# A change to a kernel

A Trainium2 kernel in raw Bass. Each change is traced through the code before it is run; then its result is given, and at the end why.

## The inputs

From the reference program:

~~~python
D_MODEL = 1024
BATCH = 1
SEQ = 512
DEPTH = 2
DEC_BATCH = 1
DEC_SEQ = 32
PAST_LEN = 512
CHUNK = 64
EPS = 1e-6
N_AB = (DEPTH + 1) // 2
N_C = DEPTH // 2
H_A = D_MODEL // 256
DK_A = 128
DV_A = 128
CONV_W = 4
A_QK = H_A * DK_A
A_V = H_A * DV_A
CONV_DIM = 2 * A_QK + A_V
H_B = D_MODEL // 256
HD_B = 128
B_W = H_B * HD_B
FOX_QBLK = 128
HQ_C = D_MODEL // 64
HKV_C = HQ_C // 4
G_C = HQ_C // HKV_C
HD_C = 64
WINDOW = 128
NB_C = WINDOW // CHUNK
H_X = 4
HD_X = 128
MEM_LEN = 256
D_FF = 4 * D_MODEL
AB_IN = CONV_DIM + A_V + 2 * H_A + 3 * B_W + H_B
AB_MIX = A_V + B_W
C_IN = (HQ_C + 2 * HKV_C) * HD_C
C_MIX = HQ_C * HD_C
kernel_name = 'hybrid_stream_gdn_fox_swa_step'
~~~

The reference program's inputs, by name, type and shape:

~~~text
x_prompt: float32 [1, 512, 1024]
mem_prompt: float32 [1, 256, 1024]
x_sample: float32 [1, 32, 1024]
state_gdn: float32 [1, 1, 4, 128, 128]
state_gdn_conv: float32 [1, 1, 3, 1536]
cache_fox_k: float32 [1, 1, 512, 4, 128]
cache_fox_v: float32 [1, 1, 512, 4, 128]
cache_fox_logf: float32 [1, 1, 512, 4]
cache_swa_k: float32 [1, 1, 128, 4, 64]
cache_swa_v: float32 [1, 1, 128, 4, 64]
cache_mem_k: float32 [2, 1, 256, 4, 128]
cache_mem_v: float32 [2, 1, 256, 4, 128]
g_mix: float32 [2, 1024]
w_in_ab: float32 [1, 1024, 3596]
conv_w_a: float32 [1, 4, 1536]
a_log_a: float32 [1, 4]
dt_bias_a: float32 [1, 4]
onorm_g_a: float32 [1, 128]
f_bias_b: float32 [1, 4]
w_out_ab: float32 [1, 1024, 1024]
w_in_c: float32 [1, 1024, 1536]
sinks_c: float32 [1, 16]
w_out_c: float32 [1, 1024, 1024]
g_mem: float32 [2, 1024]
w_xkv: float32 [2, 1024, 1024]
g_cross: float32 [2, 1024]
w_xq: float32 [2, 1024, 512]
w_xo: float32 [2, 512, 1024]
g_mlp: float32 [2, 1024]
w_up: float32 [2, 1024, 4096]
w_down: float32 [2, 4096, 1024]
g_final: float32 [1024]
~~~

## The kernel

This version passes the check below. Parts that the changes do not touch are left out, as marked.

~~~python
import concourse.bass as bass
from concourse import mybir
from contextlib import ExitStack
def build_program(nc, t):
    f32, f32r = mybir.dt.float32, mybir.dt.float32r
    ALU, ACT, AX = mybir.AluOpType, mybir.ActivationFunctionType, mybir.AxisListType
    D = t["x_prompt"].shape[2]
    NPT = t["x_prompt"].shape[1]
    NS = t["x_sample"].shape[1]
    N = NPT + NS
    HALF = N // 2
    KT = D // 128
    H = t["state_gdn"].shape[2]
    HD = 128
    NCONV = t["state_gdn_conv"].shape[3] // 128
    CW = t["conv_w_a"].shape[1]
    PAD = CW - 1
    CH = 64
    PAST = t["cache_fox_k"].shape[2]
    WIN = t["cache_swa_k"].shape[2]
# ... lines 21 to 24 left out
    NB = DFF // D
    TT = NPT // 128
    NTOK = TT + 1
    EPS = 1e-6
    BIG = 1e30
    TOK = [(j, 128 * j, 128) for j in range(TT)] + [(TT, NPT, NS)]
    UPAD = PAD + NPT + PAD + NS
    GATES = 3 * H
    LIN = {}
# ... lines 34 to 55 left out
    with ctx:
        def sem(name):
            return ctx.enter_context(nc.semaphore(name))
        cursor = [(nc.sbuf_base + 31) // 32 * 32]
        def place(name, shape, dt=f32, at=None):
            size = 4
            for n in shape[1:]:
                size *= n
            size = (size + 31) // 32 * 32
            if at is None:
                at = cursor[0]
                cursor[0] += size
            return nc.alloc_sbuf_tensor_at(name, shape, dt, offset=at)
# ... lines 69 to 71 left out
        xl_at = cursor[0]
# ... lines 73 to 81 left out
        ident = place("ident", [128, 128])
        ones = place("ones", [128, 128])
# ... lines 84 to 90 stand in the diff
        diag_mask = place("diag_mask", [128, 128])
        dist_p = place("dist_p", [128, 256])
        dist_s = place("dist_s", [NS, WIN + NS])
        NROW = 9 * KT + CW * NCONV + 1
# ... lines 95 to 97 left out
        eps_col = place("eps_col", [128, 1])
# ... lines 99 to 106 left out
        ARENA = cursor[0]
        peak = [ARENA]
        def arena(*parts):
            out, at = [], ARENA
# ... lines 111 to 122 left out
        (ua, z, vb_f, kb_f, qb_f, vb_n, Sb0, nF, PT0) = arena(
            ("ua", [128, NCONV, UPAD]), ("z", [128, H, N]),
            ("vb_f", [128, H, N]), ("kb_f", [128, H, N]), ("qb_f", [128, H, N]),
            ("vb_n", [128, NTOK, H * HD]), ("Sb0", [128, 2, N]), ("nF", [128, H, N]),
            ("PT0", [128, 2, 5 * 128]))
# ... lines 128 to 134 left out
        at = ARENA + 4 * (NCONV * UPAD + H * N)
        at = (at + 31) // 32 * 32
# ... lines 137 to 149 left out
        Gb = more("Gb", [128, NTOK, GATES])
# ... lines 151 to 153 left out
        def gbuf(name, shape):
            b = place(name, shape, f32, at=gat[0])
            size = 4
            for n in shape[1:]:
                size *= n
# ... lines 159 to 172 stand in the diff
            ("kc_rows", [128, HKV * HDC]), ("vc_rows", [128, HKV * HDC]), ("kcT", [128, 2, WIN]),
            ("SbC", [128, 2, N]), ("PTC", [128, 2, 5 * 128]))
# ... lines 175 to 184 left out
        LP = ctx.enter_context(nc.psum_tensor("LP", [128, 4, 512], f32))
        MP = ctx.enter_context(nc.psum_tensor("MP", [128, 4, 512], f32))
# ... lines 187 to 201 left out
        sq_ready, sq_used, xh_ready, xs_ready = sem("sq_ready"), sem("sq_used"), sem("xh_ready"), sem("xs_ready")
        stat_done, rstd_ready = sem("stat_done"), sem("rstd_ready")
        act_step, dve_step, pe_step = sem("act_step"), sem("dve_step"), sem("pe_step")
        stored = sem("stored")
        relu_ready, hh_ready, hsq_ready, h_ready, down_mul = (sem("relu_ready"), sem("hh_ready"),
                                                              sem("hsq_ready"), sem("h_ready"), sem("down_mul"))
        gate_pe, gate_act, gate_dve = sem("gate_pe"), sem("gate_act"), sem("gate_dve")
        conv_act, conv_dve, conv_pe = sem("conv_act"), sem("conv_dve"), sem("conv_pe")
        turn_pe, turn_act = sem("turn_pe"), sem("turn_act")
# ... lines 211 to 217 stand in the diff
        cc_loaded, cc_pe, cc_act = sem("cc_loaded"), sem("cc_pe"), sem("cc_act")
        y_pe, y_act, y_dve = sem("y_pe"), sem("y_act"), sem("y_dve")
        arena_free = sem("arena_free")
        rows_pe, rows_act = sem("rows_pe"), sem("rows_act")
        head_sq, head_sum, head_ln, head_exp, head_mul = (sem("head_sq"), sem("head_sum"), sem("head_ln"),
                                                          sem("head_exp"), sem("head_mul"))
        head_y, head_hi = sem("head_y"), sem("head_hi")
        gate_in, vpast_in = sem("gate_in"), sem("vpast_in")
        kpast_in = [sem(f"kpast_in{s}") for s in range(2)]
        s_zero, low_done = sem("s_zero"), sem("low_done")
        UNITS, GROUP = [], {}
# ... lines 229 to 234 left out
        def fox_units(sample):
            out = []
            for h in range(H):
                hd = slice(h * HD, (h + 1) * HD)
                for j, a, P in (TOK[TT:] if sample else TOK[:TT]):
# ... lines 240 to 246 left out
                    out.append(unit(kind="fox", h=h, P=P, q=[qb_f[:, h, a:a + P]], keys=[keys], scale=HD ** -0.5,
                                    S=Sb0, PT=PT0, v=v, D=HD, hi=xh[o], lo=xl[o]))
            return out
        def cross_units():
            out = []
            for h in range(0, H, 2):
                for j, a, P in TOK:
# ... lines 254 to 258 left out
                    out.append(unit(kind="cross", h=h, P=P, q=[q_x[:, g, a:a + P] for g in (h, h + 1)],
                                    keys=[[(kT[:, g, :], MEM)] for g in (h, h + 1)], scale=HD ** -0.5,
                                    S=SbX, PT=PTX, v=vv, D=HD, hi=xh[o], lo=xl[o]))
            return out
        def swa_units():
            out = []
            for h in [4 * g + e for g in range(HQ // 4) for e in range(2)]:
# ... lines 266 to 269 left out
                for j, a, P in TOK:
# ... lines 271 to 281 left out
                    out.append(unit(kind="swa", h=h, P=P, dist=dist,
                                    q=[q_c[o:o + 64, (g // 8) * 4 + g % 4, a:a + P] for g in (h, h + 2)],
                                    keys=[keys, keys], scale=1.0, S=SbC, PT=PTC, v=vv, D=HDC, hi=xh[oo], lo=xl[oo]))
            return out
        group("fox_p", fox_units(False))
        group("fox_s", fox_units(True))
        group("cross0", cross_units())
        group("swa", swa_units())
        group("cross1", cross_units())
# ... lines 291 to 303 stand in the diff
            l = int(name[-1]) if name[-1].isdigit() else 0
            if name in ("in_a", "in_b", "in_c", "mem0", "mem1", "xq0", "xq1", "out0", "out1"):
# ... lines 306 to 314 left out
        def _(sp):
# ... lines 316 to 403 left out
            sp.wait_ge(stored, 16 * STORES_TOTAL)
        @block.gpsimd
        def _(pool):
            n = [0]
            def step(inst):
                inst.then_inc(mask_done, 1)
# ... lines 410 to 416 stand in the diff
            step(pool.memset(chunk_rows[:, :, :], 0.0))
            for c in range(2):
                step(pool.memset(chunk_rows[64 * c:64 * c + 64, c, :], 1.0))
            def select(m, pattern, base, mult, op, fill):
                step(pool.affine_select(out=m, in_=m, pattern=pattern, base=base, channel_multiplier=mult,
                                        compare_op=op, fill=fill))
# ... lines 423 to 433 stand in the diff
                step(pool.memset(part, 1.0))
            for n_, s in enumerate(LEVELS):
                part = level[:, n_, :].rearrange("p (b r c) -> p b r c", r=2, c=s)[:, :, 1, :]
                select(part, [[-2 * s, 64 // s], [0, s]], 0, 1, ALU.is_ge, 0.0)
            step(pool.iota(dist_p[:, :], [[-1, 256]], base=128, channel_multiplier=1,
                           allow_small_or_imprecise_dtypes=True))
            step(pool.iota(dist_s[:, :], [[-1, WIN + NS]], base=WIN, channel_multiplier=1,
# ... lines 441 to 453 left out
        def _(pe):
# ... lines 455 to 496 left out
            def attention(name):
                u0, count = GROUP[name]
                def scores(u):
                    U = UNITS[u]
                    if u >= 2:
                        pe.wait_ge(ex_ready, u - 1)
                    for g in range(U["G"]):
                        at = g * U["nk"]
                        for kT, n in U["keys"][g]:
                            mm = pe.matmul(LP[0:U["P"], 2 * (u % 2) + at // 512, at % 512:at % 512 + n], U["q"][g],
                                           kT, start=True, stop=True, skip_group_check=True)
                            at += n
                    mm.then_inc(sc_ready, 1)
                def turn(u):
                    U = UNITS[u]
                    P, G_ = U["P"], U["G"]
# ... lines 513 to 515 left out
                    for g in range(G_):
                        at = g * U["nk"]
# ... lines 518 to 523 left out
                def values(u):
                    U = UNITS[u]
                    P, G_, last = U["P"], U["G"], len(U["v"]) - 1
                    pe.wait_ge(pt_ready, u + 1)
                    if u >= 2:
                        pe.wait_ge(ol_ready, u - 1)
                    shared = len(U["v"][0][1]) < G_
                    for g in range(1 if shared else G_):
                        w = (G_ if shared else 1) * P
                        for c, (n, v) in enumerate(U["v"]):
                            at = (c * G_ + g) * P
                            mm = pe.matmul(MP[0:U["D"], 2 + u % 2, g * P:g * P + w], v[g],
# ... lines 536 to 546 stand in the diff
            pe.wait_ge(par_loaded, 16 * 16)
            pe.transpose(MP[:, 0, 0:NROW], par_rows[:, :], ident[0:NROW, 0:NROW])
            pe.transpose(MP[:, 1, 0:PAD * NCONV], conv_rows[:, :], ident[0:PAD * NCONV, 0:PAD * NCONV]
                         ).then_inc(param_turned, 1)
            pe.wait_ge(x_loaded, 16 * NTOK)
# ... lines 552 to 628 left out
            def head_sums(first, count):
                for f in range(first, first + count):
# ... lines 631 to 633 left out
                    for half, (a, b) in enumerate(TOKENS):
                        mm = pe.matmul(LP[:, 2 * (f % 2) + half, 0:HALF], ones[:, :], sq[:, f % 2, a:b],
# ... lines 636 to 639 left out
            pe.transpose(MP[0:2 * NCONV * PAD, 0, 0:128], conv_new[:, :, :, :].rearrange("p a i f -> p (a i f)"),
                         ident[:, :]).then_inc(conv_pe, 1)
# ... lines 642 to 739 stand in the diff
                product(f"out{l}", XS, None)
# ... lines 741 to 815 left out
        def _(act):
            n = [0]
            def step(inst):
                inst.then_inc(act_step, 1)
                n[0] += 1
            def settled():
                act.wait_ge(act_step, n[0])
            def store(dst, src):
                act.dma_start(dst, src).then_inc(stored, 16)
                STORES[0] += 1
# ... lines 826 to 855 left out
            def attention(name):
# ... lines 857 to 870 left out
                def pt(u):
                    U = UNITS[u]
# ... lines 873 to 882 left out
                def high(u):
                    U = UNITS[u]
# ... lines 885 to 969 left out
            for f in range(2 * H + 1):
                if f < 2 * H:
                    head_square(f, ua[:, f, 0:N])
# ... lines 973 to 975 left out
            act.copy(conv_newT[:, :], MP[0:2 * NCONV * PAD, 0, 0:128]).then_inc(conv_act, 1)
            act.wait_ge(conv_act, 2 + NCONV + 1)
# ... lines 978 to 1019 stand in the diff
                if 1 <= h <= H:
                    head_rstd(2 * H + h - 1, 1.0 / HD)
                if h >= 2:
                    act.wait_ge(head_y, h - 1)
                    act.copy(xh[:, h - 2, :], o_a[:, h - 2, :]).then_inc(head_hi, 1)
            def layer_end(l):
                product(f"out{l}")
                act.wait_ge(stored, 16 * STORES[0])
# ... lines 1028 to 1116 left out
        def _(dve):
            n = [0]
            def step(inst):
                inst.then_inc(dve_step, 1)
                n[0] += 1
                return n[0]
            def after(count):
                dve.wait_ge(dve_step, count)
            def settled():
                after(n[0])
# ... lines 1127 to 1155 left out
            def attention(name):
# ... lines 1157 to 1170 left out
                        dve.tensor_scalar(nm[0:P, s, :], nm[0:P, s, :], U["scale"], None, ALU.mult
                                          ).then_inc(nm_ready, 1)
# ... lines 1173 to 1200 left out
                def normed(u):
                    U = UNITS[u]
# ... lines 1203 to 1215 left out
                def low(u):
                    U = UNITS[u]
# ... lines 1218 to 1301 left out
            for f in range(NCONV):
# ... lines 1303 to 1305 left out
                for i in range(CW):
                    if i == 0:
                        dve.tensor_scalar(b, ua[:, f, 0:NPT], conv_w(0, f), None, ALU.mult)
                        inst = dve.tensor_scalar(e, ua[:, f, PAD + NPT:PAD + NPT + NS], conv_w(0, f), None, ALU.mult)
                    else:
# ... lines 1311 to 1313 left out
                        inst = dve.scalar_tensor_tensor(out=e, in0=ua[:, f, PAD + NPT + i:PAD + NPT + i + NS],
                                                        scalar=conv_w(i, f), in1=e, op0=ALU.mult, op1=ALU.add)
                    inst.then_inc(conv_dve, 1)
            for f in range(2 * H):
                dve.wait_ge(head_exp, f + 1)
                dve.scalar_tensor_tensor(out=ua[:, f, 0:N], in0=ua[:, f, 0:N], scalar=HD ** -0.5 if f < H else 1.0,
# ... lines 1320 to 1405 stand in the diff
                    dve.wait_ge(head_exp, f + 1)
                    dve.scalar_tensor_tensor(out=o_a[:, h, :], in0=o_a[:, h, :], scalar=column(ONORM),
# ... lines 1408 to 1410 left out
                    dve.tensor_tensor(o_a[:, h, :], o_a[:, h, :], z[:, h, :], ALU.mult).then_inc(head_y, 1)
# ... lines 1412 to 1415 left out
            def layer_end(l):
                residual_product(f"out{l}")
                dve.wait_ge(mem_act, (KT + 1) * l + 1)
                for c in range(MEM // 128):
                    inst = dve.tensor_scalar(m_rows[:, c, :], m_rows[:, c, :], mem_rs[:, c:c + 1], None, ALU.mult)
# ... lines 1421 to 1427 left out
                _, t0, panels, tpp = LIN[f"mem{l}"]
# ... lines 1429 to 1507 left out
    _, np_, d = s["x_prompt"]
    ns = s["x_sample"][1]
    _, _, h, dk, dv = s["state_gdn"]
    cw, cdim = s["state_gdn_conv"][2:]
    win, hkv, hdc = s["cache_swa_k"][2:]
    depth, _, mem, hx, hdx = s["cache_mem_k"]
# ... lines 1514 to 1526 left out
~~~

## The check

Each version is built for the chip and then run in the instruction-level simulator with its race detector on. The run must end, and the outputs must be finite and agree with the reference within bounds. A version can fail by a data race, a semaphore race, a deadlock, NaN or inf, wrong values, a read of memory that it has not written, or a refusal by the build. The simulator fills memory that was never written with NaN and refuses most reads of bytes that still belong to an earlier tile.

## Change 1, to the kernel above

~~~diff
--- before.py
+++ after.py
@@ -84,7 +84,7 @@
         upper = place("upper", [128, NPT])
         chunk_upper = place("chunk_upper", [128, 128])
         chunk_later = place("chunk_later", [128, 128])
-        chunk_strict = place("chunk_strict", [128, 128])
+        chunk_mask = place("chunk_mask", [128, 128])
         chunk_rows = place("chunk_rows", [128, 2, 128])
         LEVELS = [1, 2, 4, 8, 16, 32]
         level = place("level", [128, len(LEVELS), 128])
@@ -159,14 +159,16 @@
             gat[0] += (size + 31) // 32 * 32
             return b
         o_a = gbuf("o_a", [128, H, N])
-        dec, LT, AT, Tm, TmT, Xm, BT, kn, vbt, kbe, kd, um, wT, qe, vnew, S, brow = [
-            gbuf(n, [128, H, 128]) for n in
-            ("dec", "LT", "AT", "Tm", "TmT", "Xm", "BT", "kn", "vbt", "kbe", "kd", "um", "wT", "qe", "vnew", "S", "brow")]
-        gsm = gbuf("gsm", [128, 16])
-        eg = gbuf("eg", [128, 2, H])
-        conv_new = gbuf("conv_new", [128, 2, PAD, NCONV])
-        conv_newT = gbuf("conv_newT", [2 * NCONV * PAD, 128])
+        LT, Tm, TmT, Xm, BT, kn, vbt, kbe, vnew = [
+            gbuf(n, [128, H, 128]) for n in ("LT", "Tm", "TmT", "Xm", "BT", "kn", "vbt", "kbe", "vnew")]
+        dec = Xm
+        AT, um, wT, qe, kd = [gbuf(n, [128, 2, H, 128]) for n in ("AT", "um", "wT", "qe", "kd")]
+        S = gbuf("S", [128, 3, H, 128])
+        gsm = gbuf("gsm", [128, 2, 16])
+        eg = gbuf("eg", [128, 2, 2, H])
         assert gat[0] <= gates_at + 4 * 2 * 5 * 128
+        conv_new = place("conv_new", [128, 2, PAD, NCONV], at=xl_at)
+        conv_newT = place("conv_newT", [2 * NCONV * PAD, 128], at=xl_at + 1024)
         (q_c, k_c, v_c, v_cn, kc_out, kc_rows, vc_rows, kcT, SbC, PTC) = arena(
             ("q_c", [128, 8, N]), ("k_c", [128, 2, N]), ("v_c", [128, 2, N]),
             ("v_cn", [128, NTOK, HKV * HDC]), ("kc_out", [128, 2, HKV * HDC]),
@@ -211,7 +213,9 @@
         sc_ready, nm_ready, ex_ready, p_ready = sem("sc_ready"), sem("nm_ready"), sem("ex_ready"), sem("p_ready")
         tr_ready, pt_ready, o_ready, oh_ready, ol_ready = (sem("tr_ready"), sem("pt_ready"), sem("o_ready"),
                                                            sem("oh_ready"), sem("ol_ready"))
-        gd_pe, gd_act, gd_dve = sem("gd_pe"), sem("gd_act"), sem("gd_dve")
+        inv_pe, inv_act, inv_dve = [[sem(f"inv_{e}{half}") for half in range(2)] for e in ("pe", "act", "dve")]
+        rec_pe, rec_act, rec_dve = sem("rec_pe"), sem("rec_act"), sem("rec_dve")
+        row_pe, row_act, row_dve = sem("row_pe"), sem("row_act"), sem("row_dve")
         s_loaded = sem("s_loaded")
         mem_loaded, mem_act, mem_dve, mem_pe = sem("mem_loaded"), sem("mem_act"), sem("mem_dve"), sem("mem_pe")
         cx_loaded, cx_pe, cx_act = sem("cx_loaded"), sem("cx_pe"), sem("cx_act")
@@ -291,13 +295,31 @@
         def out_bank(U, u):
             bank = MP[0:U["D"], 2 + u % 2, 0:U["P"] * U["G"]]
             return bank.rearrange("p (g n) -> p g n", g=U["G"]) if U["G"] > 1 else bank
-        PE_GD = ["gram", "turns"] + [f"{w}{s}" for s in LEVELS[1:] for w in ("bx", "delta")] \
-            + ["uw", "ws0", "o0", "ws1", "o1"]
-        ACT_GD = ["exps", "dec", "kn", "t_copy"] + [f"x{s}" for s in LEVELS[1:]] + ["wT", "ov"]
-        DVE_GD = ["rows", "lt", "tt1", "mul"] + [f"{w}{s}" for s in LEVELS[1:] for w in ("b", "t")] \
-            + ["u", "vn0", "s0", "vn1", "s1"]
-        def at_step(steps, name, j):
+        SIZES = LEVELS[1:]
+        INV = {"pe": ["gram", "turns"] + [f"{w}{s}" for s in SIZES for w in ("x", "delta")] + ["uw"],
+               "act": ["gram", "turns"] + [f"x{s}" for s in SIZES] + ["uw"],
+               "dve": ["gram", "turns"] + [f"delta{s}" for s in SIZES]}
+        REC = {"pe": ["ws0", "ds0", "o0", "ws1", "ds1", "o1"], "dve": ["ws0", "ds0", "ws1", "ds1"]}
+        def count_of(steps, name, j):
             return j * len(steps) + steps.index(name) + 1
+        def delta_order(j):
+            main = []
+            if j < NTOK:
+                main = [("rows",), (0, "gram"), (1, "gram"), (0, "turns"), (1, "turns"), (0, "x2"), (0, "delta2"),
+                        (1, "x2")]
+                for s in SIZES[1:]:
+                    main += [(0, f"x{s}"), (1, f"delta{s // 2}"), (0, f"delta{s}"), (1, f"x{s}")]
+                main += [(1, f"delta{SIZES[-1]}"), (0, "uw"), (1, "uw")]
+            rec = []
+            if j:
+                nch = 2 if TOK[j - 1][2] == 128 else 1
+                rec = [("rec", f"{w}{c}") for c in range(nch) for w in ("ws", "ds", "o")]
+            out = []
+            for i in range(max(len(main), 1)):
+                out += main[i:i + 1]
+                if i >= 2 and (i - 2) % 4 == 0 or not main:
+                    out, rec = out + rec[:1], rec[1:]
+            return out + rec
         STORES = [0]
         block = ctx.enter_context(nc.Block())
         def loads_of(name):
@@ -410,7 +432,7 @@
                 n[0] += 1
                 pool.wait_ge(mask_done, n[0])
             for m, v in ((ident, 0.0), (ones, 1.0), (upper, 1.0), (chunk_upper, 1.0), (chunk_later, 1.0),
-                         (chunk_strict, 1.0), (diag_mask, 0.0), (eps_col, EPS), (dist_p, 0.0), (dist_s, 0.0)):
+                         (chunk_mask, 0.0), (diag_mask, 0.0), (eps_col, EPS), (dist_p, 0.0), (dist_s, 0.0)):
                 step(pool.memset(m[:, :], v))
             step(pool.memset(level[:, :, :], 0.0))
             step(pool.memset(G[:, :, :], 0.0))
@@ -423,11 +445,11 @@
             select(ident[:, :], [[-1, 128]], 0, 1, ALU.not_equal, 1.0)
             select(upper[:, :], [[1, NPT]], 0, -1, ALU.is_ge, 0.0)
             select(chunk_upper[:, :], [[1, 128]], 0, -1, ALU.is_ge, 0.0)
-            select(chunk_strict[:, :], [[1, 128]], -1, -1, ALU.is_ge, 0.0)
+            select(chunk_mask[:, :], [[1, 128]], 0, -1, ALU.is_ge, -BIG)
             select(chunk_later[:, :], [[-1, 128]], -1, 1, ALU.is_ge, 0.0)
             select(diag_mask[:, :], [[-1, 128]], 0, 1, ALU.is_ge, -BIG)
-            for m in (chunk_upper, chunk_strict):
-                select(m[0:64, 64:128], [[0, 64]], -1, 0, ALU.is_ge, 0.0)
+            for m, v in ((chunk_upper, 0.0), (chunk_mask, -BIG)):
+                select(m[0:64, 64:128], [[0, 64]], -1, 0, ALU.is_ge, v)
             select(chunk_later[64:128, 0:64], [[0, 64]], -1, 0, ALU.is_ge, 0.0)
             for n_, s in enumerate(LEVELS):
                 part = level[:, n_, :].rearrange("p (b r c) -> p b r c", r=2, c=s)[:, :, 1, :]
@@ -536,11 +558,11 @@
                                            U["PT"][0:n, u % 2, at:at + w], start=(c == 0), stop=(c == last),
                                            skip_group_check=True)
                     mm.then_inc(o_ready, 1)
-                for i in range(count + 3):
+                for i in range(-1, count + 3):
+                    if i + 1 < count:
+                        scores(u0 + i + 1)
                     if 2 <= i < count + 2:
                         turn(u0 + i - 2)
-                    if i < count:
-                        scores(u0 + i)
                     if i >= 3:
                         values(u0 + i - 3)
             pe.wait_ge(mask_done, MASKS)
@@ -642,98 +664,119 @@
             pe.wait_ge(head_mul, 2 * H)
             pe.wait_ge(conv_act, 2 + NCONV + 1)
             pe.wait_ge(gate_act, 7)
-            def delta(j, a, P):
+            def rows(j):
+                _, a, P = TOK[j]
                 nch = 2 if P == 128 else 1
-                def done(mm, name):
-                    mm.then_inc(gd_pe, 1)
-                def dv(name, jj=j):
-                    pe.wait_ge(gd_dve, at_step(DVE_GD, name, jj))
-                def ac(name, jj=j):
-                    pe.wait_ge(gd_act, at_step(ACT_GD, name, jj))
                 if j:
-                    dv("s1", j - 1)
-                    ac("ov", j - 1)
+                    pe.wait_ge(row_act, j)
+                if j >= 2:
+                    pe.wait_ge(rec_dve, count_of(REC["dve"], "ds1", j - 2))
+                    pe.wait_ge(rec_act, j - 1)
                 for h in range(H):
-                    g = Gb[0:P, j, H + h:H + h + 1].to_broadcast([P, 128])
-                    be = Gb[0:P, j, h:h + 1].to_broadcast([P, 128])
-                    kT, qT = ua[:, H + h, a:a + P], ua[:, h, a:a + P]
-                    pe.matmul(LP[:, 0, h * P:h * P + P], g, chunk_upper[0:P, 0:P], start=True, stop=True,
-                              skip_group_check=True)
-                    pe.matmul(LP[:, 1, h * P:h * P + P], be, ident[0:P, 0:P], start=True, stop=True,
-                              skip_group_check=True)
-                    pe.matmul(LP[0:P, 2, h * P:h * P + P], kT, kT, start=True, stop=True, skip_group_check=True)
-                    pe.matmul(LP[0:P, 3, h * P:h * P + P], kT, qT, start=True, stop=True, skip_group_check=True)
+                    pe.matmul(MP[:, 0, h * P:h * P + P], Gb[0:P, j, H + h:H + h + 1].to_broadcast([P, 128]),
+                              chunk_upper[0:P, 0:P], start=True, stop=True, skip_group_check=True)
                 g4 = Gb[0:P, j, H:2 * H]
-                pe.matmul(MP[0:P, 0, 0:4], chunk_upper[0:P, 0:P], g4, start=True, stop=True, skip_group_check=True)
-                mm = pe.matmul(MP[0:P, 0, 4:8], chunk_later[0:P, 0:P], g4, start=True, stop=True,
-                               skip_group_check=True)
-                C = P // nch
+                pe.matmul(MP[0:P, 3, 0:4], chunk_upper[0:P, 0:P], g4, start=True, stop=True, skip_group_check=True)
+                pe.matmul(MP[0:P, 3, 4:8], chunk_later[0:P, 0:P], g4, start=True, stop=True, skip_group_check=True)
                 for c in range(nch):
-                    mm = pe.matmul(MP[:, 0, 8 + 4 * c:12 + 4 * c], chunk_rows[0:P, c, :], g4,
+                    mm = pe.matmul(MP[:, 3, 8 + 4 * c:12 + 4 * c], chunk_rows[0:P, c, :], g4,
                                    start=True, stop=True, skip_group_check=True)
-                done(mm, "gram")
-                dv("tt1")
-                for h in range(H):
-                    pe.transpose(MP[0:P, 1, 128 * h:128 * h + 128], ua[:, H + h, a:a + P], ident[:, :])
-                    pe.transpose(MP[0:P, 2, 128 * h:128 * h + 128], ua[:, 2 * H + h, a:a + P], ident[:, :])
-                    mm = pe.transpose(MP[0:P, 3, P * h:P * h + P], TmT[0:P, h, 0:P], ident[0:P, 0:P])
-                done(mm, "turns")
-                for s in LEVELS[1:]:
-                    dv(f"b{s}")
+                mm.then_inc(row_pe, 1)
+            def inverse(half, name, j):
+                _, a, P = TOK[j]
+                b0, b1 = 2 * half, 2 * half + 1
+                heads = (2 * half, 2 * half + 1)
+                def dve_at(step_, jj=j):
+                    pe.wait_ge(inv_dve[half], count_of(INV["dve"], step_, jj))
+                def act_at(step_, jj=j):
+                    pe.wait_ge(inv_act[half], count_of(INV["act"], step_, jj))
+                def mm_(out, lhsT, rhs, start=True, stop=True):
+                    return pe.matmul(out, lhsT, rhs, start=start, stop=stop, skip_group_check=True)
+                if name == "gram":
+                    if j:
+                        act_at("uw", j - 1)
+                        dve_at("delta32", j - 1)
+                    for i, h in enumerate(heads):
+                        g = Gb[0:P, j, H + h:H + h + 1].to_broadcast([P, P])
+                        kT, qT = ua[:, H + h, a:a + P], ua[:, h, a:a + P]
+                        mm_(LP[0:P, b0, i * P:i * P + P], g, chunk_upper[0:P, 0:P], stop=False)
+                        mm_(LP[0:P, b0, i * P:i * P + P], ident[0:P, 0:P], chunk_mask[0:P, 0:P], start=False)
+                        mm_(LP[0:P, b0, (2 + i) * P:(3 + i) * P], Gb[0:P, j, h:h + 1].to_broadcast([P, P]),
+                            ident[0:P, 0:P])
+                        mm_(LP[0:P, b1, i * P:i * P + P], kT, kT)
+                        mm = mm_(LP[0:P, b1, (2 + i) * P:(3 + i) * P], kT, qT)
+                elif name == "turns":
+                    dve_at("gram")
+                    for i, h in enumerate(heads):
+                        pe.transpose(LP[0:P, b0, 128 * i:128 * i + 128], ua[:, H + h, a:a + P], ident[:, :])
+                        pe.transpose(LP[0:P, b0, 256 + 128 * i:384 + 128 * i], ua[:, 2 * H + h, a:a + P], ident[:, :])
+                        mm = pe.transpose(LP[0:P, b1, P * i:P * i + P], TmT[0:P, h, 0:P], ident[0:P, 0:P])
+                elif name[0] == "x":
+                    s = int(name[1:])
                     if s == 2:
-                        ac("t_copy")
+                        act_at("turns")
+                        dve_at("turns")
                     else:
-                        dv(f"t{s // 2}")
+                        dve_at(f"delta{s // 2}")
+                    for i, h in enumerate(heads):
+                        mm = mm_(LP[0:P, b0, i * P:i * P + P], BT[0:P, h, 0:P], Tm[0:P, h, 0:P])
+                elif name[:5] == "delta":
+                    act_at("x" + name[5:])
+                    for i, h in enumerate(heads):
+                        if name != "delta32":
+                            mm_(LP[0:P, b1, i * P:i * P + P], TmT[0:P, h, 0:P], Xm[0:P, h, 0:P])
+                        mm = mm_(LP[0:P, b1, (2 + i) * P:(3 + i) * P], Xm[0:P, h, 0:P], TmT[0:P, h, 0:P])
+                else:
+                    dve_at("delta32")
+                    for i, h in enumerate(heads):
+                        mm_(LP[0:P, b0, 128 * i:128 * i + 128], TmT[0:P, h, 0:P], vbt[0:P, h, :])
+                        mm = mm_(LP[:, b0, 256 + P * i:256 + P * i + P], kbe[0:P, h, :], TmT[0:P, h, 0:P])
+                mm.then_inc(inv_pe[half], 1)
+            def recurrence(name, j):
+                _, a, P = TOK[j]
+                c, par = int(name[-1]), j % 2
+                C = 64 if P == 128 else P
+                r = slice(c * C, c * C + C)
+                old = 2 if j == TT else c
+                if name[:2] == "ws":
+                    if c == 0:
+                        for half in range(2):
+                            pe.wait_ge(inv_act[half], count_of(INV["act"], "uw", j))
+                        pe.wait_ge(row_dve, j + 1)
+                        if j:
+                            pe.wait_ge(rec_dve, count_of(REC["dve"], "ds1", j - 1))
+                        else:
+                            pe.wait_ge(s_zero, 1)
+                        if j == TT:
+                            pe.wait_ge(s_loaded, 16)
+                    else:
+                        pe.wait_ge(rec_dve, count_of(REC["dve"], "ds0", j))
                     for h in range(H):
-                        mm = pe.matmul(LP[0:P, 2, h * P:h * P + P], BT[0:P, h, 0:P], Tm[0:P, h, 0:P],
+                        mm = pe.matmul(MP[0:P, 1, 128 * h:128 * h + 128], wT[:, par, h, 0:P], S[:, old, h, :],
                                        start=True, stop=True, skip_group_check=True)
-                    done(mm, f"bx{s}")
-                    ac(f"x{s}")
+                elif name[:2] == "ds":
+                    pe.wait_ge(rec_dve, count_of(REC["dve"], f"ws{c}", j))
                     for h in range(H):
-                        mm = pe.matmul(LP[0:P, 3, h * P:h * P + P], TmT[0:P, h, 0:P], Xm[0:P, h, 0:P],
+                        mm = pe.matmul(MP[:, 1, 128 * h:128 * h + 128], kd[r, par, h, :], vnew[r, h, :],
                                        start=True, stop=True, skip_group_check=True)
-                        mm = pe.matmul(LP[0:P, 1, h * P:h * P + P], Xm[0:P, h, 0:P], TmT[0:P, h, 0:P],
-                                       start=True, stop=True, skip_group_check=True)
-                    done(mm, f"delta{s}")
-                dv("t32")
-                dv("mul")
-                for h in range(H):
-                    pe.matmul(MP[0:P, 2, 128 * h:128 * h + 128], TmT[0:P, h, 0:P], vbt[0:P, h, :],
-                              start=True, stop=True, skip_group_check=True)
-                    mm = pe.matmul(MP[:, 3, P * h:P * h + P], kbe[0:P, h, :], TmT[0:P, h, 0:P],
-                                   start=True, stop=True, skip_group_check=True)
-                done(mm, "uw")
-                ac("wT")
-                dv("u")
-                for c in range(2):
-                    r = slice(c * C, c * C + C)
-                    if c < nch:
-                        if c == 1:
-                            dv("s0")
-                        elif j:
-                            dv("s1", j - 1)
-                        for h in range(H):
-                            mm = pe.matmul(LP[0:P, 0, 128 * h:128 * h + 128], wT[:, h, 0:P], S[:, h, :],
-                                           start=True, stop=True, skip_group_check=True)
-                        done(mm, f"ws{c}")
-                        dv(f"vn{c}")
-                        for h in range(H):
-                            pe.matmul(MP[:, 0, P * h + c * C:P * h + c * C + C], S[:, h, :], qe[:, h, r],
-                                      start=True, stop=False, skip_group_check=True)
-                            pe.matmul(MP[:, 0, P * h + c * C:P * h + c * C + C], vnew[r, h, :], AT[r, h, r],
-                                      start=False, stop=True, skip_group_check=True)
-                            mm = pe.matmul(MP[:, 1, 128 * h:128 * h + 128], kd[r, h, :], vnew[r, h, :],
-                                           start=True, stop=True, skip_group_check=True)
-                        done(mm, f"o{c}")
+                else:
+                    if j and c == 0:
+                        pe.wait_ge(rec_act, j)
+                    for h in range(H):
+                        o = MP[:, 2, P * h + c * C:P * h + c * C + C]
+                        pe.matmul(o, S[:, old, h, :], qe[:, par, h, r], start=True, stop=False, skip_group_check=True)
+                        mm = pe.matmul(o, vnew[r, h, :], AT[r, par, h, r], start=False, stop=True,
+                                       skip_group_check=True)
+                mm.then_inc(rec_pe, 1)
+            for j in range(NTOK + 1):
+                for what in delta_order(j):
+                    if what[0] == "rows":
+                        rows(j)
+                    elif what[0] == "rec":
+                        recurrence(what[1], j - 1)
                     else:
-                        pe.wait_ge(gd_pe, at_step(PE_GD, "o0", j))
-                        pe.nop().then_inc(gd_pe, 2)
-            for j, a, P in TOK:
-                if j == TT:
-                    pe.wait_ge(s_loaded, 16)
-                elif j == 0:
-                    pe.wait_ge(s_zero, 1)
-                delta(j, a, P)
+                        inverse(*what, j)
+            pe.wait_ge(rec_act, NTOK)
             head_sums(2 * H, H)
             pe.wait_ge(low_done, H)
             def layer_end(l):
@@ -978,42 +1021,62 @@
             R = NCONV * PAD
             for s, o in ((0, "o_p_gdn_conv"), (1, "o_s_gdn_conv")):
                 store(t[o][0, 0].rearrange("i (f p) -> (i f) p", p=128), conv_newT[R * s:R * s + R, :])
-            def delta(j, a, P):
-                nch = 2 if P == 128 else 1
-                def pw(name, jj=j):
-                    act.wait_ge(gd_pe, at_step(PE_GD, name, jj))
-                def dv(name, jj=j):
-                    act.wait_ge(gd_dve, at_step(DVE_GD, name, jj))
-                def done(inst):
-                    inst.then_inc(gd_act, 1)
-                pw("gram")
-                act.activation(qe[:, :, 0:P].rearrange("p h n -> p h n"),
-                               LP[:, 0, 0:H * P].rearrange("p (h n) -> p h n", h=H), ACT.Exp)
-                act.activation(gsm[0:P, 4:12], MP[0:P, 0, 0:8], ACT.Exp)
-                done(act.activation(eg[:, 0:nch, :].rearrange("p c h -> p (c h)"), MP[:, 0, 8:8 + 4 * nch], ACT.Exp))
-                dv("rows")
-                done(act.activation(dec[0:P, :, 0:P], dec[0:P, :, 0:P], ACT.Exp))
-                pw("turns")
-                done(act.copy(kn[0:P, :, :], MP[0:P, 1, :].rearrange("p (h n) -> p h n", h=H)))
-                done(act.copy(Tm[0:P, :, 0:P], MP[0:P, 3, 0:H * P].rearrange("p (h n) -> p h n", h=H)))
-                for s in LEVELS[1:]:
-                    pw(f"bx{s}")
-                    done(act.copy(Xm[0:P, :, 0:P], LP[0:P, 2, 0:H * P].rearrange("p (h n) -> p h n", h=H)))
-                pw("uw")
-                done(act.copy(wT[:, :, 0:P], MP[:, 3, 0:H * P].rearrange("p (h n) -> p h n", h=H)))
-                pw("o1")
-                done(act.copy(o_a[:, :, a:a + P], MP[:, 0, 0:H * P].rearrange("p (h n) -> p h n", h=H)))
-            for j, a, P in TOK:
-                delta(j, a, P)
-                if j == TT - 1:
-                    act.wait_ge(gd_dve, at_step(DVE_GD, "s1", j))
-                    act.wait_ge(gd_pe, at_step(PE_GD, "o1", j))
-                    store(t["o_p_gdn_state"][0, 0].rearrange("h k v -> k h v"), S[:, :, :])
-                    act.wait_ge(stored, 16 * STORES[0])
-                    act.dma_start(S[:, :, :], t["state_gdn"][0, 0].rearrange("h k v -> k h v")).then_inc(s_loaded, 16)
-            act.wait_ge(gd_dve, at_step(DVE_GD, "s1", TT))
-            store(t["o_s_gdn_state"][0, 0].rearrange("h k v -> k h v"), S[:, :, :])
-            act.wait_ge(gd_act, NTOK * len(ACT_GD))
+            act.wait_ge(ol_ready, sum(GROUP["fox_s"]))
+            act.dma_start(S[:, 2, :, :], t["state_gdn"][0, 0].rearrange("h k v -> k h v")).then_inc(s_loaded, 16)
+            def rows(j):
+                _, a, P = TOK[j]
+                nch, par = (2 if P == 128 else 1), j % 2
+                act.wait_ge(row_pe, j + 1)
+                act.activation(qe[:, par, :, 0:P], MP[:, 0, 0:H * P].rearrange("p (h n) -> p h n", h=H), ACT.Exp)
+                act.activation(gsm[0:P, par, 0:4], MP[0:P, 3, 0:4], ACT.Copy, scale=-1.0)
+                act.activation(gsm[0:P, par, 4:12], MP[0:P, 3, 0:8], ACT.Exp)
+                act.activation(eg[:, par, 0:nch, :].rearrange("p c h -> p (c h)"), MP[:, 3, 8:8 + 4 * nch], ACT.Exp
+                               ).then_inc(row_act, 1)
+            def inverse(half, name, j):
+                _, a, P = TOK[j]
+                b0, b1, par, h0 = 2 * half, 2 * half + 1, j % 2, 2 * half
+                hs = slice(h0, h0 + 2)
+                if name[:5] == "delta":
+                    return
+                act.wait_ge(inv_pe[half], count_of(INV["pe"], name, j))
+                def two_heads(bank, at, n_, rows_=P):
+                    return LP[0:rows_, bank, at:at + 2 * n_].rearrange("p (h n) -> p h n", h=2)
+                if name == "gram":
+                    act.wait_ge(row_act, j + 1)
+                    for i in range(2):
+                        inst = act.activation(dec[0:P, h0 + i, 0:P], LP[0:P, b0, i * P:i * P + P], ACT.Exp,
+                                              bias=gsm[0:P, par, h0 + i:h0 + i + 1])
+                elif name == "turns":
+                    act.copy(kn[0:P, hs, :], two_heads(b0, 0, 128))
+                    for i in range(2):
+                        act.activation(vbt[0:P, h0 + i, :], LP[0:P, b0, 256 + 128 * i:384 + 128 * i], ACT.Copy,
+                                       scale=Gb[0:P, j, h0 + i:h0 + i + 1])
+                    inst = act.copy(Tm[0:P, hs, 0:P], two_heads(b1, 0, P))
+                elif name[0] == "x":
+                    inst = act.copy(Xm[0:P, hs, 0:P], two_heads(b0, 0, P))
+                else:
+                    act.copy(um[0:P, par, hs, :], two_heads(b0, 0, 128))
+                    inst = act.copy(wT[:, par, hs, 0:P], two_heads(b0, 256, P, 128))
+                inst.then_inc(inv_act[half], 1)
+            def recurrence(name, j):
+                _, a, P = TOK[j]
+                if name == ("o1" if P == 128 else "o0"):
+                    act.wait_ge(rec_pe, count_of(REC["pe"], name, j))
+                    act.copy(o_a[:, :, a:a + P], MP[:, 2, 0:H * P].rearrange("p (h n) -> p h n", h=H)
+                             ).then_inc(rec_act, 1)
+            for j in range(NTOK + 1):
+                for what in delta_order(j):
+                    if what[0] == "rows":
+                        rows(j)
+                    elif what[0] == "rec":
+                        recurrence(what[1], j - 1)
+                    else:
+                        inverse(*what, j)
+            act.wait_ge(rec_dve, count_of(REC["dve"], "ds0", TT))
+            store(t["o_p_gdn_state"][0, 0].rearrange("h k v -> k h v"), S[:, 0, :, :])
+            store(t["o_s_gdn_state"][0, 0].rearrange("h k v -> k h v"), S[:, 1, :, :])
+            act.wait_ge(rec_act, NTOK)
+            act.wait_ge(stored, 16 * (STORES[0] - 2))
             for h in range(H + 2):
                 if h < H:
                     head_square(2 * H + h, o_a[:, h, :])
@@ -1320,86 +1383,87 @@
                                          in1=(rstd, acc)[f % 2][:, :], op0=ALU.mult, op1=ALU.mult
                                          ).then_inc(head_mul, 1)
             dve.wait_ge(gate_act, 7)
-            dve.memset(S[:, :, :], 0.0).then_inc(s_zero, 1)
-            def delta(j, a, P):
-                nch = 2 if P == 128 else 1
-                C = P // nch
-                def pw(name, jj=j):
-                    dve.wait_ge(gd_pe, at_step(PE_GD, name, jj))
-                def aw(name, jj=j):
-                    dve.wait_ge(gd_act, at_step(ACT_GD, name, jj))
+            dve.memset(S[:, 0, :, :], 0.0).then_inc(s_zero, 1)
+            def rows(j):
+                _, a, P = TOK[j]
+                par = j % 2
+                dve.wait_ge(row_act, j + 1)
+                dve.tensor_tensor(gsm[0:P, par, 12:16], Gb[0:P, j, 0:H], gsm[0:P, par, 4:8], ALU.mult)
+                dve.tensor_tensor(qe[:, par, :, 0:P], qe[:, par, :, 0:P], ua[:, 0:H, a:a + P], ALU.mult
+                                  ).then_inc(row_dve, 1)
+            def inverse(half, name, j):
+                _, a, P = TOK[j]
+                b0, b1, par, h0 = 2 * half, 2 * half + 1, j % 2, 2 * half
+                hs = slice(h0, h0 + 2)
+                def two_heads(bank, at):
+                    return LP[0:P, bank, at:at + 2 * P].rearrange("p (h n) -> p h n", h=2)
+                def over(m):
+                    return m.rearrange("p (o n) -> p o n", o=1).to_broadcast([P, 2, P])
                 def done(inst):
-                    inst.then_inc(gd_dve, 1)
-                def own(name):
-                    dve.wait_ge(gd_dve, at_step(DVE_GD, name, j))
-                def heads(v):
-                    return v.rearrange("p (h n) -> p h n", h=H)
-                def over(m):
-                    return m.rearrange("p (o n) -> p o n", o=1).to_broadcast([P, H, P])
-                pw("gram")
-                aw("exps")
-                step(dve.tensor_copy(gsm[0:P, 0:4], MP[0:P, 0, 0:4]))
-                settled()
-                for h in range(H):
-                    inst = dve.tensor_scalar(dec[0:P, h, 0:P], LP[0:P, 0, h * P:h * P + P], gsm[0:P, h:h + 1], 0.0,
-                                             ALU.subtract, ALU.min)
-                done(inst)
-                aw("dec")
-                step(dve.tensor_tensor(LT[0:P, :, 0:P], heads(LP[0:P, 2, 0:H * P]), dec[0:P, :, 0:P], ALU.mult))
-                step(dve.tensor_tensor(AT[0:P, :, 0:P], heads(LP[0:P, 3, 0:H * P]), dec[0:P, :, 0:P], ALU.mult))
-                settled()
-                step(dve.tensor_tensor(LT[0:P, :, 0:P], LT[0:P, :, 0:P], heads(LP[0:P, 1, 0:H * P]), ALU.mult))
-                step(dve.tensor_tensor(AT[0:P, :, 0:P], AT[0:P, :, 0:P], over(chunk_upper[0:P, 0:P]), ALU.mult))
-                settled()
-                done(dve.tensor_tensor(LT[0:P, :, 0:P], LT[0:P, :, 0:P], over(chunk_strict[0:P, 0:P]), ALU.mult))
-                own("lt")
-                step(dve.tensor_tensor(BT[0:P, :, 0:P], LT[0:P, :, 0:P], over(level[0:P, 0, 0:P]), ALU.mult))
-                settled()
-                done(dve.tensor_tensor(TmT[0:P, :, 0:P], over(ident[0:P, 0:P]), BT[0:P, :, 0:P], ALU.subtract))
-                aw("kn")
-                pw("turns")
-                step(dve.tensor_tensor(gsm[0:P, 12:16], Gb[0:P, j, 0:H], gsm[0:P, 4:8], ALU.mult))
-                settled()
-                for h in range(H):
-                    dve.tensor_scalar(kbe[0:P, h, :], kn[0:P, h, :], gsm[0:P, 12 + h:13 + h], None, ALU.mult)
-                    dve.tensor_scalar(kd[0:P, h, :], kn[0:P, h, :], gsm[0:P, 8 + h:9 + h], None, ALU.mult)
-                    dve.tensor_scalar(vbt[0:P, h, :], MP[0:P, 2, 128 * h:128 * h + 128], Gb[0:P, j, h:h + 1], None,
-                                      ALU.mult)
-                done(dve.tensor_tensor(qe[:, :, 0:P], qe[:, :, 0:P], ua[:, 0:H, a:a + P], ALU.mult))
-                own("tt1")
-                for n_, s in enumerate(LEVELS):
-                    if s == 1:
-                        continue
-                    if s > 2:
-                        pw(f"bx{s // 2}")
-                    done(dve.tensor_tensor(BT[0:P, :, 0:P], LT[0:P, :, 0:P], over(level[0:P, n_, 0:P]), ALU.mult))
-                    pw(f"delta{s}")
-                    if s == 2:
-                        aw("t_copy")
-                    dve.tensor_tensor(Tm[0:P, :, 0:P], Tm[0:P, :, 0:P], heads(LP[0:P, 3, 0:H * P]), ALU.subtract)
-                    done(dve.tensor_tensor(TmT[0:P, :, 0:P], TmT[0:P, :, 0:P], heads(LP[0:P, 1, 0:H * P]),
-                                           ALU.subtract))
-                    own(f"t{s}")
-                pw("uw")
-                done(dve.tensor_copy(um[0:P, :, :], heads(MP[0:P, 2, :])))
-                own("u")
-                for c in range(2):
-                    if c >= nch:
-                        dve.nop().then_inc(gd_dve, 2)
-                        continue
-                    r = slice(c * C, c * C + C)
-                    pw(f"ws{c}")
-                    done(dve.tensor_tensor(vnew[r, :, :], um[r, :, :], heads(LP[r, 0, :]), ALU.subtract))
-                    pw(f"o{c}")
+                    inst.then_inc(inv_dve[half], 1)
+                def mask(s):
+                    return dve.tensor_tensor(BT[0:P, hs, 0:P], LT[0:P, hs, 0:P],
+                                             over(level[0:P, LEVELS.index(s), 0:P]), ALU.mult)
+                if name == "gram":
+                    dve.wait_ge(inv_act[half], count_of(INV["act"], "gram", j))
+                    c = step(dve.tensor_tensor(LT[0:P, hs, 0:P], two_heads(b1, 0), dec[0:P, hs, 0:P], ALU.mult))
+                    d_ = step(dve.tensor_tensor(AT[0:P, par, hs, 0:P], two_heads(b1, 2 * P), dec[0:P, hs, 0:P],
+                                                ALU.mult))
+                    after(c)
+                    c = step(dve.tensor_tensor(LT[0:P, hs, 0:P], LT[0:P, hs, 0:P], two_heads(b0, 2 * P), ALU.mult))
+                    after(c)
+                    c = step(mask(1))
+                    after(c)
+                    done(dve.tensor_tensor(TmT[0:P, hs, 0:P], over(ident[0:P, 0:P]), BT[0:P, hs, 0:P], ALU.subtract))
+                elif name == "turns":
+                    dve.wait_ge(inv_dve[half], count_of(INV["dve"], "gram", j))
+                    c = mask(2)
+                    dve.wait_ge(row_dve, j + 1)
+                    dve.wait_ge(inv_act[half], count_of(INV["act"], "turns", j))
+                    for i in range(2):
+                        dve.tensor_scalar(kbe[0:P, h0 + i, :], kn[0:P, h0 + i, :], gsm[0:P, par, 12 + h0 + i:13 + h0 + i],
+                                          None, ALU.mult)
+                        inst = dve.tensor_scalar(kd[0:P, par, h0 + i, :], kn[0:P, h0 + i, :],
+                                                 gsm[0:P, par, 8 + h0 + i:9 + h0 + i], None, ALU.mult)
+                    done(inst)
+                elif name[:5] == "delta":
+                    s = int(name[5:])
+                    dve.wait_ge(inv_pe[half], count_of(INV["pe"], name, j))
+                    dve.wait_ge(inv_dve[half], count_of(INV["dve"], "turns" if s == 2 else f"delta{s // 2}", j))
+                    if s < SIZES[-1]:
+                        dve.tensor_tensor(Tm[0:P, hs, 0:P], Tm[0:P, hs, 0:P], two_heads(b1, 0), ALU.subtract)
+                        mask(2 * s)
+                    done(dve.tensor_tensor(TmT[0:P, hs, 0:P], TmT[0:P, hs, 0:P], two_heads(b1, 2 * P), ALU.subtract))
+            def recurrence(name, j):
+                _, a, P = TOK[j]
+                c, par = int(name[-1]), j % 2
+                C = 64 if P == 128 else P
+                r = slice(c * C, c * C + C)
+                old, new = (2, 1) if j == TT else (c, 1 - c)
+                if name[0] == "o":
+                    return
+                dve.wait_ge(rec_pe, count_of(REC["pe"], name, j))
+                if name[:2] == "ws":
+                    inst = dve.tensor_tensor(vnew[r, :, :], um[r, par, :, :],
+                                             MP[r, 1, :].rearrange("p (h n) -> p h n", h=H), ALU.subtract)
+                else:
+                    if j or c:
+                        dve.wait_ge(rec_dve, count_of(REC["dve"], f"ws{c}", j))
                     for h in range(H):
-                        inst = dve.scalar_tensor_tensor(out=S[:, h, :], in0=S[:, h, :], scalar=eg[:, c, h:h + 1],
+                        inst = dve.scalar_tensor_tensor(out=S[:, new, h, :], in0=S[:, old, h, :],
+                                                        scalar=eg[:, par, c, h:h + 1],
                                                         in1=MP[:, 1, 128 * h:128 * h + 128], op0=ALU.mult, op1=ALU.add)
-                    done(inst)
-                    own(f"s{c}")
-            for j, a, P in TOK:
-                if j == TT:
+                inst.then_inc(rec_dve, 1)
+            for j in range(NTOK + 1):
+                if j == NTOK:
                     dve.wait_ge(s_loaded, 16)
-                delta(j, a, P)
+                for what in delta_order(j):
+                    if what[0] == "rows":
+                        rows(j)
+                    elif what[0] == "rec":
+                        recurrence(what[1], j - 1)
+                    else:
+                        inverse(*what, j)
             for h in range(H + 1):
                 if h < H:
                     f = 2 * H + h
~~~

### Trace

Step 1. Hunks in order.
- `chunk_strict` becomes `chunk_mask`, 0 or -BIG.
- Gate-area buffers: `dec = Xm`; `AT, um, wT, qe, kd` get two parities; `S` gets three slots; `conv_new` and `conv_newT` move to `xl_at`.
- Semaphores `gd_*` become `inv_*[half]`, `rec_*`, `row_*`.
- Step tables and `delta_order` replace the `*_GD` lists.
- Pool fills the new mask.
- PE attention issues `scores` one unit earlier.
- PE, ACT and DVE delta are split into `rows`, `inverse` and `recurrence`, over LP 0-3 and MP 0-3.
- ACT loads the sample state early, stores both states at the end, and waits on `16 * (STORES[0] - 2)`.

Step 2. Mask. The memset gives 0; `select(chunk_mask..., 0, -1, ALU.is_ge, -BIG)` keeps columns at or after the row. The block `[0:64, 64:128]` has base -1, so it takes -BIG. The gram pair starts with cumulative g and adds ident times mask with `start=False`, directly after its own `start=True`. The PSUM page in the Trainium skill says a start clears bits over the bank, not data; each pair is complete before the next start. Then `dec = exp(cum[n] - cum[m])`, 0 elsewhere, with bias `gsm[...,0:4]` from the scale -1 copy. ACT waits `row_act, j + 1` before reading it. Finite.

Step 3. Is the lost strict mask missed? LT keeps a diagonal, but only `mask(s)` reads the finished LT. The printed select bounds p from below; an upper row bound is not visible in the printed lines. The old inversion needed one too, since strictness alone would leave in-block terms at s = 2. Nothing printed shows a fault here.

Step 4. Space. H = 4, N = 544. o_a is 8704 B, then 9 + 10 + 3 = 22 units of 2048 = 45056, gsm 128, eg 64: 53952 B. If the area starts at vb_f, then vb_f, kb_f, qb_f (26112), vb_n 10240, Sb0 4352, nF 8704 and PT0 5120 make 54528. That leaves 576. The start of `gat` is in left-out lines; the sum is compatible with the assert.

Step 5. Inverse, half 0, j = 0. Gram writes LP 0 and 1; ACT reads bank 0; DVE waits for ACT, then reads both. "turns" waits `dve_at("gram")`, so both readers are finished. x2 waits ACT turns and DVE turns. delta2 waits ACT x2 and writes bank 1, last read by ACT turns. x4 waits DVE delta2. uw waits delta32, and the next gram waits uw and delta32 of j-1. Half 1 has banks 2 and 3. Is `dec` overwritten as Xm too early? x2 follows DVE turns, which follows gram; the AT multiply `d_` is covered because the later `after(c)` count includes it. Ordered.

Step 6. DVE chains. `mask(2)` follows a wait on inv_dve gram. `kbe` reads gsm 12.. after `row_dve, j + 1`. delta waits on its previous step, so Tm and TmT read after write and BT write after write are covered. The PE reads of BT and TmT end before `inv_pe` delta.

Step 7. Recurrence. j = 0: ws0 waits both uw, row_dve 1 and s_zero; DVE writes vnew; ds0 waits ws0; DVE writes S[1] from S[0]; o0 reads S[0]; ws1 waits ds0; ds1 writes S[0] only after PE passed o0 in order. j = 2 `rows` waits rec_dve 4 and rec_act 1, so parity 0 is free. j = TT = 4: old 2, new 1, C = 32; ws0 is rec_pe 25, ds0 is rec_dve 18. S[1] was last read by o1 of j = 3, rec_pe 24, before 26. S[2] has `s_loaded` waits on PE and DVE. MP bank 2 reuse waits `rec_act, j`.

Step 8. Deadlock. All engines walk the same `delta_order`, and the waits of PE's rows(j) reach only work emitted in iteration j-1 or earlier. In attention, `scores(u)` waits ex_ready u-1, with turn u-4 already issued. ACT and DVE loop orders are in left-out lines; a double-buffered S needs turn u-4 before ex u-2, which the new order just supplies.

Step 9. Operands. DVE instructions have at most one PSUM tensor input; `vnew[64:128]`, `um` and MP share quadrant 2. Broadcast stationary `[P, P]` is within 128 columns. ACT Copy takes a `[P, 1]` scale. Nothing illegal is seen.

Step 10. The moved conv buffers. `conv_newT` lies at `xl_at + 1024`, 512 B, inside xl's first 2176 B slot if xl starts there. Its placement lines are left out, as are conv_new's writers; whether the in-projections have finished reading xl by then cannot be read. The old slot in the gate area was not on xl and needed no such order. Who overwrites it later? The low halves of o_a: `head_hi` and then `low_done` on DVE, slot h = 0 first. Who reads it? Two DMAs `store(... conv_newT[R * s:R * s + R, :])`, on `stored`. So the stores must finish before the low write.

Step 11. What orders them? After delta, ACT issues two more `store(...)` of S[:,0] and S[:,1], also on `stored`, and then `act.wait_ge(stored, 16 * (STORES[0] - 2))`. With n stores issued, the value 16(n-2) is meant to say that all but the last two are done. Does it? All n DMAs raise one semaphore in pieces of 16. At the wait, ACT has waited on `stored` for none of conv stores n-3 and n-2 and state stores n-1 and n. Increments from the state stores can supply the count in place of a conv store's. The DMA page says completion is not FIFO per issuing engine, and that a shared semaphore can pass a threshold through a later DMA's engine completions. HWDGE also writes 16 - k immediately: the conv stores have 36 source rows, so few engines may be used, while 128-partition state stores use 16.

Step 12. Does another line close it? The old code waited `16 * STORES[0]`, the full count, after its prompt state store. Here no wait on `stored` stands between the conv stores and the state stores in the printed lines. The later full wait in `layer_end` comes after the low write. So different increments can meet this wait.

Step 13. Weighing. The delta split and parities are ordered. The met fault is the partial wait on a semaphore with two later DMAs outstanding: a semaphore race by construction. Left-out attention order and xl readers are lesser risks. The remaining doubt is whether the detector treats one queue's DMAs as finishing in order, in which case the version would pass. Forecast: a semaphore race is reported at the ACT wait on `stored`.

Verdict before the run: it fails with a semaphore race (chance of passing: 34 in 100).

### Result

The version failed with a semaphore race.

~~~text
SemaphoreRace: Activation (I-10383) waits for semaphore $122 stored >= 224, which can be met by Activation (I-10119) (incremented it to 208), Activation (I-10120) (incremented it to 224) and also by Activation (I-10379) (incremented it to 240), Activation (I-10380) (incremented it to 256): on hardware the wait may pass after either.
~~~

## Trying a fix

Step 11 found this fault. The message's 208 and 224 are the `conv_newT` stores, I-10119 and I-10120; 240 and 256 are the state stores, I-10379 and I-10380. The wait for 224 must stand before those two are issued, which still leaves them in flight.

~~~diff
--- before.py
+++ after.py
@@ -1073,9 +1073,9 @@
                     else:
                         inverse(*what, j)
+            act.wait_ge(stored, 16 * STORES[0])
             act.wait_ge(rec_dve, count_of(REC["dve"], "ds0", TT))
             store(t["o_p_gdn_state"][0, 0].rearrange("h k v -> k h v"), S[:, 0, :, :])
             store(t["o_s_gdn_state"][0, 0].rearrange("h k v -> k h v"), S[:, 1, :, :])
             act.wait_ge(rec_act, NTOK)
-            act.wait_ge(stored, 16 * (STORES[0] - 2))
             for h in range(H + 2):
                 if h < H:
~~~

At the new place the count is 224 and equals everything issued so far, so only a complete set meets it; the state increments are ordered after the wait. `head_hi` still follows it, so the low halves cannot overtake the conv stores. The state stores stay outstanding until the full wait in `layer_end`, and `S` has no printed writer before that. Left-out arena users, the early xl readers and faults hidden by the first stop remain the risk. Chance of passing: 80 in 100.

The patched version passed the check.

The run confirms the cause: after the move the wait on `stored` passes. The patched version was not run on a chip. The patch cures the fault. ACT now waits for the conv stores before it issues the state stores, so that overlap is given up. "must stand before those two are issued" is too strong: `16 * STORES[0]` at the old place, 256, would close it too, but would wait for the state stores.

## Why change 1 failed

Among DMA increments that the waiter does not yet know to have landed, as here, a wait may leave one uncounted only if it is ordered after the wait or after the increments that the wait counts. The state stores' increments were ordered after neither. That rule is settled from the tools' source. Before the change, `conv_newT` had its own slot and ACT waited for the full count.

The trace in hindsight. Step 11 decided it, and step 12 rightly found no printed `stored` wait between the two pairs of stores.

Step 11's "few engines may be used" is loose: if both sides of a conv store keep 36 as their slowest dimension, the rule of the DMA page gives k = 12.

Step 13's doubt, that the detector might treat "one queue's DMAs as finishing in order", is settled by the failing run: it does not. The patched version, which differs only in where the wait for 224 stands, also settles the open points of steps 3, 4, 8 and 10 for the simulator.

Those steps leaned on left-out lines: the level masks, the start of `gat`, the ACT and DVE attention loops, and xl's readers and low writes.

To carry over. When a change waits for all but the last DMAs on a shared semaphore, check whether the later DMAs can fill the count. The wait is safe if each uncounted increment is ordered after the wait or after the increments it counts. Where neither holds, wait for the full total of what has been issued by then, or give the later DMAs a separate semaphore.
